# A change to a kernel

A Trainium2 kernel in raw Bass. Each change is traced through the code before it is run; then its result is given, and at the end why.

## The inputs

From the reference program:

~~~python
D_MODEL = 2048
BATCH = 1
SEQ = 256
DEPTH = 1
CTX_LEN = 256
GRID_W = 64
ATTN_HEADS = 8
ATTN_HEAD_DIM = 64
ATTN_VALUE_DIM = 2 * ATTN_HEAD_DIM
ATTN_WIDTH = ATTN_HEADS * ATTN_VALUE_DIM
QK_WIDTH = 2 * ATTN_HEADS * ATTN_HEAD_DIM
ROPE_THETA = 10000.0
Q_BLOCK = 128
POOL_WINDOWS = (2, 4, 8, 16)
POOL_GROUPS = len(POOL_WINDOWS)
POOL_WIDTH = D_MODEL // 2
POOL_GROUP_DIM = POOL_WIDTH // POOL_GROUPS
N_BRANCHES = 2
D_FF = 4 * D_MODEL
EPS = 1e-6
Q_OFF = 0
K_OFF = Q_OFF + QK_WIDTH
V_OFF = K_OFF + QK_WIDTH
P_OFF = V_OFF + ATTN_WIDTH
G_OFF = P_OFF + POOL_WIDTH
IN_WIDTH = G_OFF + N_BRANCHES * D_MODEL
DEPTH_2 = 2
N_MIXERS = 3
HEAD_DIM = 64
ROPE_DIM = HEAD_DIM // 4
ROPE_THETA_2 = 500000.0
NORM_EPS = 1e-5
A_HEADS = D_MODEL // HEAD_DIM
A_KV_HEADS = A_HEADS // 8
A_GROUP = A_HEADS // A_KV_HEADS
A_WIDTH = A_HEADS * HEAD_DIM
A_KV_WIDTH = A_KV_HEADS * HEAD_DIM
A_IN = 2 * A_WIDTH + 2 * A_KV_WIDTH
A_WINDOW = 128
A_QBLOCK = 128
B_HEADS = D_MODEL // HEAD_DIM
def setup_inputs(seed=0):
    out = dict(first_inputs(seed))
    for name, value in second_inputs(seed + 1).items():
        if name != "x":
            out[name + "_2"] = value
    return out
def setup_inputs(seed=0):
    import zlib
    import numpy as np
    out = dict(_drawn_inputs(seed))
    spreads = {}
    factors = {'q_norm_w': 4.414,
     'k_norm_w': 3.638,
     'lambda_q1': 8.0,
     'lambda_q2': 3.935,
     'norm_w_2': 8.0,
     'final_norm_w_2': 2.784,
     'a_sinks_2': 8.0,
     'b_cmp_k_pos_2': 8.0,
     'b_cmp_k_w1_2': 3.632,
     'b_cmp_k_w2_2': 3.637,
     'b_cmp_v_pos_2': 6.603}
    for name, (base, spread) in spreads.items():
        noise = np.random.default_rng([zlib.crc32(name.encode()), seed]).standard_normal(out[name].shape)
        drawn = base * np.exp(spread * noise) if base else spread * noise
        out[name] = __import__('jax').numpy.asarray(drawn.astype(out[name].dtype))
    for name, factor in factors.items():
        out[name] = (out[name] * factor).astype(out[name].dtype)
    return out
~~~

## The kernel

This version passes the check below. Parts that the changes do not touch are left out, as marked.

~~~python
from contextlib import ExitStack
import concourse.bass as bass
import concourse.mybir as mybir
import numpy as np
F32, F32R, I32 = mybir.dt.float32, mybir.dt.float32r, mybir.dt.int32
ACT = mybir.ActivationFunctionType
ALU = mybir.AluOpType
AX = mybir.AxisListType
P = 128
D = 2048
KT = D // P
NW = 512
UK = 4
L = 256
T = L // P
# ... lines 16 to 19 left out
HD = 64
# ... lines 21 to 26 left out
PHASES = [("front", 32, 48), ("att", 32, 8), ("up", 16, 8), ("wo", 16, 4),
          ("mlp", 128, 48), ("a_in", 20, 5), ("a_z", 16, 4), ("a_out", 16, 4), ("b_att", 29, 8), ("b_z", 16, 4),
          ("b_out", 16, 4)]
UNIT, GROUP = {}, {}
UNITS = _g = 0
for _name, _nu, _ng in PHASES:
    UNIT[_name], GROUP[_name] = UNITS, _g
# ... lines 34 to 42 stand in the diff
CONDITIONS_FIRST = 8
CONDITIONS_AT = [n for quarter in FRONT_CONDITIONS for n in quarter]
SUM = {"norm": 0, "gates": 32, "mlp": 48}
# ... lines 46 to 65 left out
BUILD = {}
_b = 0
for _name, _nb in BUILDS:
    BUILD[_name] = _b
# ... lines 70 to 73 left out
ROUNDS = 8
# ... lines 75 to 84 left out
def plus(base, step, i):
    return base if i is None else base + step * i
def dit_kernel(nc, a, out):
    ctx = ExitStack()
    sb = lambda n, s, d=F32: ctx.enter_context(nc.sbuf_tensor(n, s, d))
    sem = lambda n: ctx.enter_context(nc.semaphore(n))
    v3 = lambda ap, n: ap.rearrange("p (t n) -> p t n", n=n)
    raw = sb("raw", [P, 4, UK, NW])
    whi = sb("whi", [P, 2, UK, NW], F32R)
    wlo = sb("wlo", [P, 2, UK, NW], F32R)
    xhi = sb("xhi", [P, KT, L], F32R)
    xlo = sb("xlo", [P, KT, L], F32R)
    with nc.sbuf_tensor("hhi", [P, 8, L], F32R) as hhi, nc.sbuf_tensor("hlo", [P, 8, L], F32R) as hlo:
        pass
    qkv = sb("qkv", [P, 10240])
    with nc.sbuf_tensor("front", [P, 8192], F32), nc.sbuf_tensor("ghi", [P, KT, L], F32R) as ghi, \
            nc.sbuf_tensor("glo", [P, KT, L], F32R) as glo:
        pass
    with nc.sbuf_tensor("front2", [P, 12288], F32), nc.sbuf_tensor("chi", [P, 4, L], F32R) as chi, \
            nc.sbuf_tensor("clo", [P, 4, L], F32R) as clo:
        pass
    arena = sb("arena", [P, 16384])
    res, rows, big = arena[:, 0:4096], arena[:, 4096:8192], arena[:, 8192:16384]
# ... lines 108 to 116 left out
    silu_c = sb("silu_c", [P, 2, KT])
# ... lines 118 to 206 left out
    acc = ctx.enter_context(nc.psum_tensor("acc", [P, 4, NW], F32))
# ... lines 208 to 212 left out
    hi_ready, lo_ready = sem("hi_ready"), sem("lo_ready")
# ... lines 214 to 216 left out
    hi_rounded, xt_ready = sem("hi_rounded"), sem("xt_ready")
# ... lines 218 to 237 left out
    squared, res_done, norm_ready = (sem(n) for n in ("squared", "res_done", "norm_ready"))
# ... lines 239 to 241 left out
    masks_in, roped, dup_ready, norm_set = (sem(n) for n in ("masks_in", "roped", "dup_ready", "norm_set"))
# ... lines 243 to 254 left out
    def front_destination(p):
        b, rows = FRONT_PRODUCTS[p // 12][p % 12]
        name, j = FRONT[b]
        return front_out[name, rows][:, :, j * NW:(j + 1) * NW]
    def front_done(eng, p):
        (quarter, n) = divmod(p, 12)
        b, rows = FRONT_PRODUCTS[quarter][n]
# ... lines 262 to 282 left out
    def _(sp):
# ... lines 284 to 325 left out
        for quarter in range(4):
# ... lines 327 to 358 left out
        for t, half, through, n in ((0, 0, final_act, 1), (0, 1, final_act, 2), (1, 0, final_dve, 1), (1, 1, final_act, 3)):
# ... lines 360 to 364 left out
    def _(pool):
        pool.memset(neghalf[:, :], -0.5).then_inc(half_set, 1)
        first = [
# ... lines 368 to 425 left out
        at = ATTN["a"]
# ... lines 427 to 453 left out
    def _(act):
# ... lines 455 to 457 left out
        def split_halves(first, n, i=None, per=0, loads=0):
            loads = loads or per
            for k, half in ((h // 2, h % 2) for h in range(first, first + n)):
                if k < UNITS:
                    n = LOAD_OF_UNIT[k]
                    if half == 0:
                        act.wait_ge(raw_in[n % 4], plus(16 * (n // 4 + 1), 4 * loads, i))
                    if k >= 2:
                        act.wait_ge(units_used, plus(2 * k - 3 + half, 2 * per, i))
                    on = slice(half * UK // 2, (half + 1) * UK // 2)
                    act.activation(whi[:, k % 2, on], raw[:, n % 4, on], ACT.Copy).then_inc(hi_ready, 1)
        def split(u, n, i=None, per=0, loads=0):
            split_halves(2 * u, 2 * n, i, per, loads)
        def group_done(last, i=None, per=0):
            act.wait_ge(units_used, plus(2 * last + 2, 2 * per, i))
        def banks(g):
            return acc[:, 2 * (g % 2):2 * (g % 2) + 2, :]
        def build(g, k, dst, scale=None, shift=None, i=None, per=0):
            bank = turn[:, g % 2, :]
            act.wait_ge(turned, plus(g + 1, per, i))
            out2 = dst[:, k:k + 2, :].rearrange("p k n -> p (k n)")
            if scale is None:
                act.activation(out2, bank, ACT.Copy).then_inc(hi_rounded, 1)
            elif shift is None:
                for n in range(2):
                    ins = act.activation(dst[:, k + n, :], bank[:, n * L:(n + 1) * L], ACT.Copy, scale=scale(k + n))
                ins.then_inc(hi_rounded, 1)
            else:
                if g % 8 >= 2:
                    act.wait_ge(xt_ready, g - 1)
# ... lines 488 to 491 left out
                act.activation(out2, mtmp[:, g % 2, :], ACT.Copy).then_inc(hi_rounded, 1)
# ... lines 493 to 509 left out
        def copy_front_condition(m):
            act.wait_ge(cond_used, 4 * m + 4)
            act.wait_ge(modcol_ready, 1 + m)
            act.activation(modrow1, aux[:, 0, :], ACT.Copy).then_inc(modrow_ready, 1)
        def front_build(n):
            quarter, rows, pair = n // 4, n // 2 % 2, n % 2
            scale, shift = ((scale_x, shift_x), (scale_ctx, shift_ctx))[rows]
            dst = (xhi[:, 4 * quarter + 2 * pair:4 * quarter + 2 * pair + 2, :], chi[:, 2 * pair:2 * pair + 2, :])[rows]
            act.wait_ge(turned, n + 1)
            act.wait_ge(cond_ready, quarter + 1)
            if n >= 2:
                act.wait_ge(xt_ready, n - 1)
            if rows:
                act.wait_ge(units_used, 16 * quarter)
            for c in range(2):
                kt = 4 * quarter + 2 * pair + c
                ins = act.activation(mtmp[:, n % 2, c * L:(c + 1) * L], turn[:, n % 2, c * L:(c + 1) * L], ACT.Identity,
                                     scale=scale[:, kt:kt + 1], bias=shift[:, kt:kt + 1])
            link(ins)
            act.activation(dst.rearrange("p k n -> p (k n)"), mtmp[:, n % 2, :], ACT.Copy).then_inc(hi_rounded, 1)
# ... lines 530 to 541 left out
        for quarter in range(4):
            for b in range(8):
                u = 8 * quarter + b
                products = [12 * quarter + p for p, (c, _) in enumerate(FRONT_PRODUCTS[quarter]) if c == b]
                if quarter == 0 and len(products) == 2 and b != 3:
                    take_product(products[0])
                if (quarter, b) == (0, 2):
# ... lines 549 to 554 stand in the diff
                if (quarter, b) == (0, 1):
                    act.wait_ge(ctx_in, 16)
                    for i in range(T, 2 * T):
                        first_squares(i)
                if quarter and b == 1:
# ... lines 560 to 566 stand in the diff
                            front_build(4 * (quarter + 1) + n)
                if quarter == 1 and b == 0:
# ... lines 569 to 578 left out
        u0, g0 = UNIT["att"], GROUP["att"]
# ... lines 580 to 596 left out
        for h in range(HEADS1):
            act.wait_ge(slab_turned, 1 + (h + 1))
            act.activation(slabT, aux_flat[:, 0:768], ACT.Copy).then_inc(slabT_ready, 1)
            def exponentials(t):
                act.wait_ge(max1, plus(t + 1, T, h))
# ... lines 602 to 605 left out
            def copy_probs(t):
                act.wait_ge(attn_turned, plus(t + 1, T, h))
                act.activation(probT, aux[:, 0, :], ACT.Copy).then_inc(attnT_ready, 1)
            def copy_output(t):
                act.wait_ge(head_out, plus(t + 1, T, h))
                act.activation(orow[:, t, :], acc[:, 2, 0:VD], ACT.Copy).then_inc(head_sq, 1)
# ... lines 612 to 637 left out
                build(BUILD["mix"] + g, mix_tile(2 * g), ghi, lambda k: 0.5)
        u0 = UNIT["up"]
# ... lines 640 to 644 left out
        def squares(n, group, junk, tiles=range(T)):
            cols = slice(n * NW, (n + 1) * NW)
            for t in tiles:
                if len(tiles) == 1 and t == 0:
                    act.wait_ge(first_rows_added, 1 if group < GROUP["mlp"] else 2)
# ... lines 650 to 653 left out
        def build_rows(g, t, k, dst):
            act.wait_ge(turned, BUILD["mlp"] + g + 1)
            if g >= 2:
                act.wait_ge(xt_ready, BUILD["mlp"] + g - 1)
# ... lines 658 to 662 left out
            act.activation(dst[:, k:k + 4, t * P:(t + 1) * P], v3(mtmp[:, g % 2, :], P), ACT.Copy).then_inc(hi_rounded, 1)
# ... lines 664 to 670 left out
        u0 = 2 * UNIT["mlp"]
# ... lines 672 to 684 left out
        def quarter(e, u0, b0, loads=16):
# ... lines 686 to 721 left out
        quarter(None, UNIT["mlp"] + 7 * 16, BUILD["hidden"] + 7 * 4)
# ... lines 723 to 726 left out
            act.wait_ge(norm_turned, n + 1)
            act.activation(at["norm"], aux[:, 1, 0:L], ACT.Copy).then_inc(norm_copied, 1)
        u0 = UNIT["a_in"]
        for g in range(5):
            if g == 0:
                split(u0 + 2, 1)
                for n in (6, 7):
                    build(BUILD["a"] + n, 2 * n, xhi, norm_a)
                mean_squares()
                split(u0 + 3, 3)
            else:
                split(u0 + 4 * g + 2, 3)
                copy_turned("a_k" if g == 1 else f"a_q{g - 2}")
                if g == 1:
                    copy_norm(0, ATTN["a"])
                split(u0 + 4 * g + 5, 1)
            group_done(u0 + 4 * g + 3)
            if g == 0:
                act.wait_ge(norm_ready, 1)
# ... lines 746 to 748 left out
        def attention(name):
            at = ATTN[name]
            slots, s0, r0, z0 = at["slots"], at["slot0"], at["round0"], at["group0"]
            ns = ROUNDS * slots
            first = 2 * UNIT[at["z"]]
# ... lines 754 to 773 left out
            def gate_tanhs(g):
                act.wait_ge(acc_freed, GROUP[at["z"]] + g + 1)
                act.wait_ge(taken, r0 + 2 * g)
                act.activation(at["gate"], at["half"][g], ACT.Tanh).then_inc(gate_tanh, 1)
# ... lines 778 to 807 left out
        u0, g0 = UNIT["b_att"], GROUP["b_att"]
# ... lines 809 to 868 left out
        for t in range(T):
# ... lines 870 to 872 left out
            for half in range(t, 2):
                part = rows3[:, t, half * W1:(half + 1) * W1]
                act.activation(part, part, ACT.Copy, scale=rstd[:, t:t + 1]).then_inc(final_act, 1)
    @block.vector
    def _(dve):
# ... lines 878 to 880 left out
        def split_halves(first, n, i=None, per=0):
            for k, half in ((h // 2, h % 2) for h in range(first, first + n)):
                if k < UNITS:
                    on = slice(half * UK // 2, (half + 1) * UK // 2)
                    dve.wait_ge(hi_ready, plus(2 * k + 1 + half, 2 * per, i))
                    dve.tensor_tensor(wlo[:, k % 2, on], raw[:, LOAD_OF_UNIT[k] % 4, on], whi[:, k % 2, on].bitcast(F32), ALU.subtract)\
                       .then_inc(lo_ready, 1)
        def split(u, n, i=None, per=0):
            split_halves(2 * u, 2 * n, i, per)
# ... lines 890 to 893 left out
        def build(g, k, hi, lo, scale=None, shift=False, i=None, per=0):
# ... lines 895 to 919 left out
        def first_norm(t0):
            dve.wait_ge(rstd_ready, t0 // T + 1)
            for i in range(t0, t0 + T):
                part = arena[:, i * D:(i + 1) * D]
# ... lines 924 to 942 left out
        def front_build(n):
            to = 2 * (n % 2) + (0 if n // 2 % 2 else 4 * (n // 4))
            hi, lo = (chi, clo) if n // 2 % 2 else (xhi, xlo)
            dve.wait_ge(hi_rounded, n + 1)
            flat = lambda x: x[:, to:to + 2, :].rearrange("p k n -> p (k n)")
            dve.tensor_tensor(flat(lo), mtmp[:, n % 2, :], flat(hi).bitcast(F32), ALU.subtract).then_inc(xt_ready, 1)
# ... lines 949 to 980 left out
        halves = lambda x: x.rearrange("p s (c f two d) -> p s c f two d", c=2, f=2, two=2)
# ... lines 982 to 1001 left out
        def sum_rows(total, c, k, tiles, i=None):
            n = LOAD_OF_SUM[c]
            if tiles[0] == 0:
                dve.wait_ge(raw_in[n % 4], plus(16 * (n // 4 + 1), 80, i))
            for kk in tiles:
                kt = UK * k + kk
# ... lines 1008 to 1014 left out
            if tiles[-1] == UK - 1:
                ins.then_inc(cond_summed, 1)
                dve.wait_ge(cond_summed, plus(c + 1, 4, i))
# ... lines 1018 to 1026 left out
        front_build(0)
        split_halves(0, 1)
        front_build(1)
        split_halves(1, 3)
        for quarter in range(4):
# ... lines 1032 to 1050 stand in the diff
                    finish_slab(None)
                    dve.wait_ge(norm_columns, 8)
# ... lines 1053 to 1072 left out
        u0 = UNIT["att"]
# ... lines 1074 to 1077 left out
        def head(h, i, squares=True, last=False):
            def maximum(t):
                dve.wait_ge(scores1, plus(t + 1, T, h))
                link(dve.tensor_reduce(lam[:, 0:2], turn[:, :, :], AX.X, ALU.max), i)
                dve.tensor_scalar(lam[:, 0:2], lam[:, 0:2], -(HD ** -0.5), None, ALU.mult).then_inc(max1, 1)
            def probabilities(t):
                dve.wait_ge(exp1, 1 + (plus(t + 1, T, h)))
# ... lines 1085 to 1088 left out
            def output(t):
                root = RMS["att1"] + (2 if last else 3) + t
                dve.wait_ge(head_sq, 1 + (plus(t + 1, T, h)))
# ... lines 1092 to 1094 left out
                dve.wait_ge(rstd_ready, plus(root, 3, h))
# ... lines 1096 to 1119 left out
            if squares:
                dve.wait_ge(slab_turned, 1 + plus(2, 1, h))
# ... lines 1122 to 1138 left out
        def add_condition(b):
# ... lines 1140 to 1142 left out
            part = (ga_b, gm_b)[b // 4][:, (b % 4) * NW:(b % 4 + 1) * NW]
            dve.tensor_tensor(part, aux[:, 1 if b < 4 else b % 2, :], part, ALU.add).then_inc(modcol_taken, 1)
        def build_mix(i):
            for g in (2 * i, 2 * i + 1):
                build(BUILD["mix"] + g, mix_tile(2 * g), ghi, glo, lambda k: 0.5)
# ... lines 1148 to 1201 left out
        def norm_rows(t, n):
            part = slice(n * NW, (n + 1) * NW)
            dve.wait_ge(rstd_ready, RMS["mlp"] + t + 1)
            dve.tensor_scalar(rows3[:, t, part], res3[:, t, part], rstd[:, t:t + 1], None, ALU.mult).then_inc(normed, 1)
        def build_rows(g, t, k):
            tok = slice(t * P, (t + 1) * P)
            dve.wait_ge(hi_rounded, BUILD["mlp"] + g + 1)
            dve.tensor_tensor(xlo[:, k:k + 4, tok], v3(mtmp[:, g % 2, :], P), xhi[:, k:k + 4, tok].bitcast(F32), ALU.subtract)\
               .then_inc(xt_ready, 1)
# ... lines 1211 to 1215 left out
        split_halves(2 * UNIT["mlp"], 1)
        norm_rows(0, 2)
        norm_rows(0, 3)
# ... lines 1219 to 1227 stand in the diff
        split_halves(2 * UNIT["mlp"] + 3, 1)
        build_rows(2, 1, 0)
# ... lines 1230 to 1232 left out
        for g in range(4, 8):
            build(BUILD["mlp"] + g, 2 * g, xhi, xlo, shift=True)
# ... lines 1235 to 1238 left out
        def quarter(e, u0, g0, b0, s0, last=False, conditions=False):
# ... lines 1240 to 1244 left out
            def square(n):
                dve.wait_ge(acc_freed, plus(g0 + n + 1, 6, e))
                part = hid[:, :, n * NW:(n + 1) * NW]
                dve.tensor_tensor(part, part, part, ALU.mult).then_inc(squared, 1)
# ... lines 1249 to 1268 left out
            for n in range(4):
# ... lines 1270 to 1279 left out
                part = yacc[:, :, cols]
                if n == 0:
                    dve.wait_ge(zeroed, 1)
                dve.tensor_tensor(part, banks(n), part, ALU.add).then_inc(acc_freed, 1)
                if last:
                    dve.wait_ge(modcol_taken, 1 + CONDITIONS1 + 8)
                    dve.wait_ge(acc_freed, g0 + 2 + n + 1)
                    link(dve.tensor_tensor(part, part, bc(gm_b[:, cols].unsqueeze(1), [P, T, NW]), ALU.mult))
                    dve.tensor_tensor(res3[:, :, cols], res3[:, :, cols], part, ALU.add).then_inc(res_done, 1)
            if not last:
                split(u0 + 18, 1, e, 16)
        def norms(n, root):
# ... lines 1292 to 1296 left out
            dve.tensor_scalar(norm_half[:, :], rstd[:, 0:T], 0.5, None, ALU.mult).then_inc(norm_ready, 1)
        with dve.Fori(0, 4) as e:
            end = looped(12, 4)
            quarter(e, UNIT["mlp"], GROUP["mlp"], BUILD["hidden"], 0, conditions=True)
            end()
# ... lines 1302 to 1312 stand in the diff
            cos, sin = (bc(w[:, :, :].unsqueeze(2), shape) for w in (ropc, rops))
            tmp = [r[:, 0:T * n_heads * ROT].rearrange("p (t h d) -> p t h d", t=T, d=ROT) for r in rope_t]
# ... lines 1315 to 1321 left out
        def twice(src):
            src = src.rearrange("p t (g d) -> p t g d", g=KVG)
            dve.tensor_copy(kdup[:, :, :, 0:HD], src)
            dve.tensor_copy(kdup[:, :, :, HD:P], src).then_inc(dup_ready, 1)
        def spread_norm(at):
            dve.tensor_copy(at["norm_w"], bc(norm_half.unsqueeze(2), [P, T, P])).then_inc(norm_set, 1)
        spread_norm(ATTN["a"])
        dve.wait_ge(acc_freed, GROUP["a_in"] + 1)
        link(rotate(heads_of(kv_a[:, :, 0:256], KVG), KVG))
        twice(kv_a[:, :, 0:256])
        dve.tensor_scalar(sinks[:, :], sinks[:, :], -1.0, None, ALU.mult).then_inc(sinks_set, 1)
        dve.wait_ge(sinks_set, 1)
        split(UNIT["a_in"] + 6, 4)
        for i in range(4):
            dve.wait_ge(acc_freed, GROUP["a_in"] + 2 + i)
# ... lines 1337 to 1340 left out
        def attention(name):
            at = ATTN[name]
            slots, s0, r0, z0 = at["slots"], at["slot0"], at["round0"], at["group0"]
            ns = ROUNDS * slots
            first = 2 * UNIT[at["z"]]
            gate3 = v3(at["gate"], L)
            def half_gate(g):
                group_done(UNIT[at["z"]] + 4 * g + 3)
                dve.wait_ge(norm_copied, z0 // KVG + 1)
                dve.tensor_tensor(v3(at["half"][g], L), acc[:, 2:4, :].rearrange("p b (c n) -> p (b c) n", c=2),
                                  bc(at["norm"].unsqueeze(1), [P, 4, L]), ALU.mult).then_inc(acc_freed, 1)
# ... lines 1352 to 1389 left out
            def outputs(n):
# ... lines 1391 to 1393 left out
                else:
                    dve.wait_ge(summed, s0 + slots * (n + 1))
                dve.wait_ge(gated, r0 + n)
                dve.tensor_tensor(v3(at["o"][n], P), v3(aux[:, n % 2, :], P), gate3[:, :, t * P:(t + 1) * P], ALU.mult)                   .then_inc(taken, 1)
            def outputs_low(n):
                g, t = divmod(n, T)
                tiles, tok = slice(4 * g, 4 * g + 4), slice(t * P, (t + 1) * P)
                dve.wait_ge(o_hi, r0 + n + 1)
                dve.tensor_tensor(glo[:, tiles, tok], v3(at["o"][n], P), ghi[:, tiles, tok].bitcast(F32), ALU.subtract)                   .then_inc(gated, 1)
# ... lines 1403 to 1422 left out
                dve.tensor_tensor(sc, sc, bc(cmp_s.unsqueeze(2), [P, HG, NC]), ALU.mult).then_inc(cmp_weighed, 1)
# ... lines 1424 to 1431 stand in the diff
                    outputs_low(n - 3 // slots - 1)
                if 1 <= q <= ns:
                    weigh(q - 1)
                if q < ns and n % T == 1 and i == 1:
                    gate(n // T)
                if i == 2 % slots and n >= 2 // slots + 1:
                    outputs(n - 2 // slots - 1)
                if name == "b" and i == 0 and n < ROUNDS:
                    compressed_maxima(n)
                elif name == "b" and q == ns:
                    dve.wait_ge(cmp_scored, ROUNDS + 1)
                    dve.tensor_copy(cmp_pT, aux[0:HG * NC, 0, P:2 * P]).then_inc(cmp_pT_ready, 1)
# ... lines 1444 to 1454 stand in the diff
            part = res3[:, tiles, n * NW:(n + 1) * NW]
            return dve.tensor_tensor(part, banks(GROUP[name] + n)[:, tiles], part, ALU.add)
        dve.wait_ge(masks_in, 16)
        attention("a")
        for i in range(3, 16):
            split(UNIT["a_out"] + i + 2, 1)
            for g in NEXT_ROWS.get(i, ()):
# ... lines 1462 to 1540 left out
    @block.tensor
    def _(pe):
# ... lines 1543 to 1562 stand in the diff
            for t in range(T):
                for k, tiles in ((2, (0, 1, 2, 3)), (3, (0, 1)), (3, (2, 3))):
                    if between is not None and (t, k, tiles[0]) == (T - 1, 3, 2):
                        between()
                    mm = multiply(u + k - 2, k, 4, bank0, 0, hi, lo, tiles=tiles, tile=tile, rows=(t,), used=t == T - 1)
                if t == 0:
                    mm.then_inc(first_rows_done, 1)
        def product(u0, g, k_units, k_first=0, hi=xhi, lo=xlo, built=None, i=None, per=0, g_count=0, g_per=0):
# ... lines 1571 to 1579 stand in the diff
            for kk in range(UK):
                kt = UK * k + kk
                mm = pe.matmul(bank[32 * kk:32 * (kk + 1), :], cflat[:, 2 * kt:2 * kt + 32], raw[:, n % 4, kk],
                               start=k == 0, stop=k == 3, tile_position=(0, 32 * kk))
            mm.then_inc(cond_used, 1)
        def front_condition(c):
            if c % 4 == 0:
                pe.wait_ge(modrow_ready, c // 4)
            condition(c, c % 4, aux[:, 0, :])
# ... lines 1589 to 1594 left out
        def norm_column(g, columns):
            pe.wait_ge(cond_summed, 4 * g + 4)
            pe.wait_ge(modcol_taken, 1 + columns)
# ... lines 1598 to 1601 left out
        def front_rows(n):
            quarter, src, pair = n // 4, (res3, rows3)[n // 2 % 2], n % 2
            if n >= 2:
                pe.wait_ge(xt_ready, n - 1)
            for k in range(2):
                for t in range(T):
                    kt = 4 * quarter + 2 * pair + k
                    mm = pe.transpose(turn[:, n % 2, k * L + t * P:k * L + (t + 1) * P], src[:, t, kt * P:(kt + 1) * P], ident[:, :])
            mm.then_inc(turned, 1)
        def turn_rows(name, src, pairs=range(8), i=None, per=0, ready=None):
            for g in pairs:
# ... lines 1613 to 1615 left out
                if n >= 2:
                    pe.wait_ge(xt_ready, plus(n - 1, per, i))
                for k in range(2):
                    for t in range(T):
                        mm = pe.transpose(turn[:, n % 2, k * L + t * P:k * L + (t + 1) * P],
# ... lines 1621 to 1633 stand in the diff
                        turn_rows(build, src, (4 + kk,), ready=ready)
        def turned_groups(name, count, build, src):
            first_group(name, build, src)
            product(UNIT[name] + 4, GROUP[name] + 1, 4, built=built(build), g_count=GROUP[name] + 1)
            groups(name, count // 2 - 1, first=2, build=build)
        def groups(name, turns, first=0, build=None):
# ... lines 1640 to 1660 left out
        next_condition, columns = 8, 2
        for p, (quarter, (b, rows)) in enumerate((q, x) for q in range(4) for x in FRONT_PRODUCTS[q]):
# ... lines 1663 to 1665 left out
            for part in range(2):
                pe.wait_ge(xt_ready, 4 * quarter + 2 * rows + part + 1)
                hi, lo, k_first = (chi, clo, 0) if rows else (xhi, xlo, 4 * quarter)
                mm = multiply(u, 0, 1, 2 * (p % 2), k_first, hi, lo, tiles=(2 * part, 2 * part + 1), used=rows == shared)
            if shared and rows == 0:
                mm.then_inc(shared_done, 1)
            if (b, rows) == ((1, 0) if quarter else (3, 0)):
                if quarter == 0:
# ... lines 1674 to 1679 stand in the diff
                if (b, rows) == (6, 0):
                    front_columns(2 * (quarter + 1) + 1)
# ... lines 1682 to 1691 stand in the diff
                pe.wait_ge(pool_in, 16)
                pe.wait_ge(acc_freed, 12 * quarter + 2)
                for n in range(2 * (b - 3), 2 * (b - 3) + 2):
                    if n >= 2:
                        pe.wait_ge(pooled_copied, n - 1)
                    else:
                        pe.wait_ge(xt_ready, BUILD["mix"])
# ... lines 1699 to 1705 left out
        u0, g0 = UNIT["att"], GROUP["att"]
# ... lines 1707 to 1713 left out
        def pool_product(g):
            if g == 0:
                pe.wait_ge(pool_in, 32)
                pe.wait_ge(acc_freed, g0)
# ... lines 1718 to 1724 left out
        for h in range(HEADS1):
            def fill(k):
                if k == 0:
                    pe.wait_ge(acc_freed, g0 + h - (h == 0))
                multiply(u0 + k, k, 4, 0, i=h, per=4)
            def scores(t):
                pe.wait_ge(exp1, 1 + (plus(t, T, h)))
# ... lines 1732 to 1735 left out
            def turn_probs(t):
                pe.wait_ge(attn1, plus(t + 1, T, h))
# ... lines 1738 to 1740 left out
            def output(t):
                pe.wait_ge(attnT_ready, plus(t + 1, T, h))
                pe.wait_ge(head_sq, 1 + plus(t, T, h))
# ... lines 1744 to 1771 left out
        u0, g0 = UNIT["up"], GROUP["up"]
# ... lines 1773 to 1780 left out
        for i in range(4):
            for k in range(4):
                if k % 2 == 0:
                    pe.wait_ge(acc_freed, g0 + 2 * i + k // 2 - 1)
# ... lines 1785 to 1793 left out
        u0, g0 = UNIT["wo"], GROUP["wo"]
        for n in range(4):
# ... lines 1796 to 1802 stand in the diff
                if k == 3 and n == 0 or k == 1 and n > 1:
                    sum_rows(max(n, 1))
        def turn_tiles(g, t, k):
            pe.wait_ge(normed, 4 + 4 * t + k // 4 + 1)
            pe.wait_ge(xt_ready, BUILD["mlp"] + g - 1)
            for n in range(4):
                mm = pe.transpose(turn[:, g % 2, n * P:(n + 1) * P], rows3[:, t, (k + n) * P:(k + n + 1) * P], ident[:, :])
            mm.then_inc(turned, 1)
# ... lines 1811 to 1839 stand in the diff
            def hidden(pairs):
                turn_rows(b0, hid, pairs, i=e, per=4,
                          ready=lambda g: pe.wait_ge(squared, plus(s0 + g // 2 + 1, 2, e)))
            if first:
# ... lines 1844 to 1846 left out
            pe.wait_ge(acc_freed, plus(g0, 6, e))
            for k in range(4):
                multiply(u0 + 4 + k, k, 4, 2, i=e, per=16)
                if last and k in (0, 3):
                    for b in (4, 5) if k == 0 else (6, 7):
                        sum_rows(b)
# ... lines 1853 to 1865 stand in the diff
                    for tiles in ((0, 1), (2, 3)):
                        multiply(u0 + 8 + 2 * n + k, k, 2, 2 * (n % 2), 0, hhi, hlo, e, 16, tiles=tiles)
                        if last and k == 1 and tiles[0] == 0:
                            turn_rows("a", res3, (2 * n - 2, 2 * n - 1), ready=lambda g: pe.wait_ge(res_done, g // 2 + 1))
        quarter(None, u0, g0, BUILD["hidden"], 0, first=True)
# ... lines 1871 to 1888 left out
            mm.then_inc(norm_turned, 1)
        u0, g0 = UNIT["a_in"], GROUP["a_in"]
# ... lines 1891 to 1900 stand in the diff
                    turn_norm(0, ATTN["a"])
                if g >= 2 and k == 2:
                    turn_queries("a", g - 2)
        def multiply_gate(u, k, tiles):
            for kk in tiles:
                if kk % 2 == 0:
                    pe.wait_ge(hi_ready, 2 * u + 1 + kk // 2)
                kt = UK * k + kk
                w_hi, w_lo = whi[:, u % 2, kk], wlo[:, u % 2, kk]
                for w, x in ((w_hi, xhi), (w_hi, xlo), (w_lo, xhi)):
                    if w is w_lo and kk % 2 == 0:
                        pe.wait_ge(lo_ready, 2 * u + 1 + kk // 2)
# ... lines 1913 to 1918 left out
        def multiply_out(name, i, tiles=range(UK)):
            n, k = OUT_ORDER[i]
            multiply(UNIT[name] + i, k, 4, 2 * ((GROUP[name] + n) % 2), 0, ghi, glo, tiles=tiles)
        def attention(name):
            at = ATTN[name]
            slots, s0, r0, z0 = at["slots"], at["slot0"], at["round0"], at["group0"]
            ns = ROUNDS * slots
            def fill(half):
                u, part = divmod(half, 2)
                tiles = (0, 1) if part == 0 else (2, 3)
# ... lines 1929 to 1997 left out
            def compressed_outputs(n):
                pe.wait_ge(cmp_pT_ready, n + 1)
                pe.wait_ge(v_wide_ready, n // T + 1)
                for j in range(4):
                    mm = pe.matmul(aux[:, n % 2, j * P:(j + 1) * P], v_wide[:, j * P:(j + 1) * P], cmp_pT, start=False, stop=True,
                                   skip_group_check=True)
                mm.then_inc(round_summed, 1)
            def outputs_of(q):
                outputs(q)
                if name == "b" and q % slots == slots - 1:
                    compressed_outputs(q // slots)
# ... lines 2009 to 2015 left out
            fill(3)
# ... lines 2017 to 2030 stand in the diff
                if name == "b" and i == slots - 1:
                    compressed(n)
            fill(36)
            outputs_of(ns - 2)
            turn_probs(ns - 1)
            fill(37)
            outputs_of(ns - 1)
            pe.wait_ge(topped, 4 * (s0 + ns))
# ... lines 2039 to 2046 left out
        through = lambda g: pe.wait_ge(acc_freed, GROUP["a_out"] + g // 2 + 1)
# ... lines 2048 to 2050 left out
                turn_rows("b", res3, NEXT_ROWS[i], ready=through)
        u0, g1 = UNIT["b_att"], GROUP["b_att"]
# ... lines 2053 to 2061 stand in the diff
        pe.wait_ge(acc_freed, g0 + 2)
        gates_bank = 2 * ((g0 + 3) % 2)
        u = u0 + 12
        for kt in range(KT):
            if kt % 8 == 0:
                pe.wait_ge(lo_ready, 2 * u + 1 + kt // 8)
# ... lines 2068 to 2107 left out
        pe.wait_ge(xt_ready, BUILD["b"] + 8)
        pe.wait_ge(zeroed, 3)
        for u in range(16):
            if u % 4 == 0:
                pe.wait_ge(acc_freed, g0 + 4 + u // 4 - 1)
# ... lines 2113 to 2125 left out
def shape_constants():
# ... lines 2127 to 2132 left out
    for g, w in enumerate((2, 4, 8, 16)):
        for t in range(L):
            lo, hi = max(t - w // 2, 0), min(t + w - w // 2, L)
# ... lines 2136 to 2138 left out
    half = HD // 2
# ... lines 2140 to 2145 left out
        for tiles in (slice(0, 2), slice(2, 4)):
# ... lines 2147 to 2189 left out
~~~

## The check

Each version is built for the chip and then run in the instruction-level simulator with its race detector on. The run must end, and the outputs must be finite and agree with the reference within bounds. A version can fail by a data race, a semaphore race, a deadlock, NaN or inf, wrong values, a read of memory that it has not written, or a refusal by the build. The simulator fills memory that was never written with NaN and refuses most reads of bytes that still belong to an earlier tile.

## Change 1, to the kernel above

~~~diff
--- before.py
+++ after.py
@@ -34,9 +34,10 @@
     UNITS, _g = UNITS + _nu, _g + _ng
 FRONT = [("u", 0), ("u", 1), ("k", 0), ("k", 1), ("q", 0), ("q", 1), ("v", 0), ("v", 1)]
 FRONT_COLS = {"q": 0, "k": W1, "v": 2 * W1, "u": 3 * W1}
-FRONT_CONDITIONS = ((0, 1, 2, 1, 2, 2, 1, 1), (1, 1, 1, 1, 1, 1, 1, 1), (1, 1, 1, 1, 1, 1, 0, 0))
-CONDITION_DONE, COLUMNS_AT = (3, 1, 1), (4, 2, 2)
-FRONT_SUMS = ((0, 0, 1, 1, 0, 0, 2, 2), (0, 0, 2, 2, 0, 0, 2, 2), (0, 0, 2, 2, 0, 0, 2, 2), (1, 1, 2, 2, 1, 1, 2, 0))
+EARLY_CONDITIONS = {2: 1, 3: 3}
+FRONT_CONDITIONS = ((0, 4, 1, 1, 1, 1, 1, 1), (1, 1, 1, 1, 1, 1, 1, 1), (1, 1, 1, 1, 1, 1, 0, 0))
+COLUMNS_AT = 2
+FRONT_SUMS = ((0, 0, 2, 0, 0, 0, 2, 2), (0, 0, 2, 2, 0, 0, 2, 2), (0, 0, 2, 2, 0, 0, 2, 2), (1, 1, 2, 2, 1, 1, 2, 0))
 BY_BLOCK = [(b, rows) for b, (name, _) in enumerate(FRONT) for rows in range(2 if name in "kv" else 1)]
 FRONT_PRODUCTS = [[(0, 0), (1, 0), (2, 0), (3, 0), (2, 1), (3, 1)] + BY_BLOCK[6:]] + 3 * [BY_BLOCK]
 CONDITIONS1 = 8
@@ -549,6 +550,7 @@
                     take_product(products[0] + 1)
                     for n in range(2):
                         front_build(2 + n)
+                    copy_front_condition(2)
                 split(u + 2, 1)
                 if quarter == 0:
                     take_product(products[-1])
@@ -560,7 +562,7 @@
                     for n in range(2):
                         front_build(4 * quarter + 2 + n)
                 if quarter < 3:
-                    if b in (CONDITION_DONE[quarter], 5):
+                    if b == 5 or quarter and b == 1:
                         copy_front_condition(2 * (quarter + 1) + (b == 5))
                     if b == 6:
                         for n in range(2):
@@ -1032,19 +1034,18 @@
             for b in range(8):
                 products = [12 * quarter + p for p, (c, _) in enumerate(FRONT_PRODUCTS[quarter]) if c == b]
                 sums = FRONT_SUMS[quarter][b]
-                if quarter < 3 and b == COLUMNS_AT[quarter] + 1:
+                if quarter < 3 and b == COLUMNS_AT + 1:
                     take_front_condition(2 * (quarter + 1))
                 if (quarter, b) == (0, 2):
                     first_mean(T)
                     first_norm(T)
+                    for n in range(2):
+                        front_build(2 + n)
                 norm_summed = sum_for_norm(min(sums, 1))
                 if quarter and len(products) == 2:
                     add_product(products[0])
                 if quarter < 3 and b == 6:
                     take_front_condition(2 * (quarter + 1) + 1)
-                if (quarter, b) == (0, 2):
-                    for n in range(2):
-                        front_build(2 + n)
                 if (quarter, b) == (3, 7):
                     dve.wait_ge(pooled, 4)
                     rotate(0, None, RMS["att1"] + 1)
@@ -1219,9 +1220,8 @@
         group_done(UNIT["wo"] + 15)
         add_rows(1).then_inc(acc_freed, 1)
         build_rows(0, 0, 0)
-        split_halves(2 * UNIT["mlp"] + 1, 1)
         mean_of_blocks(1, 4 + 4 * T, EPS1)
-        split_halves(2 * UNIT["mlp"] + 2, 1)
+        split_halves(2 * UNIT["mlp"] + 1, 2)
         norm_rows(1, 0)
         build_rows(1, 0, 4)
         norm_rows(1, 1)
@@ -1302,11 +1302,12 @@
         with dve.Fori(0, 3) as e:
             quarter(e, UNIT["mlp"] + 4 * 16, GROUP["mlp"] + 4 * 6, BUILD["hidden"] + 4 * 4, 8)
         quarter(None, UNIT["mlp"] + 7 * 16, GROUP["mlp"] + 7 * 6, BUILD["hidden"] + 7 * 4, 14, last=True)
-        split(UNIT["a_in"] + 2, 1)
+        split_halves(2 * UNIT["a_in"] + 4, 3)
         for g in (6, 7):
             build(BUILD["a"] + g, 2 * g, xhi, xlo, norm_a)
+        split_halves(2 * UNIT["a_in"] + 7, 1)
         norms(1, RMS["a"])
-        split(UNIT["a_in"] + 3, 3)
+        split(UNIT["a_in"] + 4, 2)
         def rotate(x, n_heads, i=None):
             x1, x2 = x[:, :, :, 0:ROT], x[:, :, :, ROT:2 * ROT]
             shape = [P, T, n_heads, ROT]
@@ -1424,8 +1425,7 @@
             split_halves(first + 4, 4)
             for q in range(ns + 4):
                 n, i = divmod(q, slots)
-                if q < ns and n % T == 1 and i == 0:
-                    half_gate(n // T)
+                last_of_gate = q < ns and n % T == 0 and i == slots - 1
                 if q < ns:
                     maxima(q)
                 if i == 3 % slots and n >= 3 // slots + 1:
@@ -1444,11 +1444,15 @@
                 if name == "b" and i == 1 and n < ROUNDS:
                     compressed_weights(n)
                 if q < ns:
-                    split_halves(first + 8 + at["halves"] * q, at["halves"])
+                    split_halves(first + 8 + at["halves"] * q, at["halves"] - last_of_gate)
                 elif q == ns:
                     split_halves(first + 8 + at["halves"] * q, 1)
+                if last_of_gate:
+                    half_gate(n // T)
                 if 1 <= q <= ns:
                     copy_probs(q - 1)
+                if last_of_gate:
+                    split_halves(first + 7 + at["halves"] * (q + 1), 1)
                 if q == ns:
                     split_halves(first + 9 + at["halves"] * q, 1)
         def add_output(name, n, tiles=slice(0, T)):
@@ -1543,20 +1547,28 @@
         for signal, n in ((modcol_ready, 1), (slab_turned, 1)):
             pe.sem_inc(signal, n)
         def multiply(u, k, k_units, bank0, k_first=0, hi=xhi, lo=xlo, i=None, per=0, tiles=range(UK), used=True, tile=lambda kt: kt,
-                     rows=range(T)):
-            for kk in tiles:
-                if kk % 2 == 0:
-                    pe.wait_ge(hi_ready, plus(2 * u + 1 + kk // 2, 2 * per, i))
-                kt = k_first + UK * k + kk
-                w_hi, w_lo = whi[:, u % 2, kk], wlo[:, u % 2, kk]
-                for x, w in ((hi, w_hi), (lo, w_hi), (hi, w_lo)):
-                    if w is w_lo and kk % 2 == 0:
-                        pe.wait_ge(lo_ready, plus(2 * u + 1 + kk // 2, 2 * per, i))
-                    for t in rows:
-                        mm = pe.matmul(acc[:, bank0 + t, :], x[:, tile(kt), t * P:(t + 1) * P], w,
-                                       start=kt == k_first and x is hi and w is w_hi,
-                                       stop=kt == k_first + UK * k_units - 1 and w is w_lo, skip_group_check=True)
-                if kk % 2 == 1 and used:
+                     rows=range(T), rounded=None):
+            for half in range(2):
+                pair = [kk for kk in tiles if kk // 2 == half]
+                if not pair:
+                    continue
+                if pair[0] % 2 == 0:
+                    pe.wait_ge(hi_ready, plus(2 * u + 1 + half, 2 * per, i))
+                if rounded is not None:
+                    pe.wait_ge(hi_rounded, rounded)
+                for x, w in ((hi, whi), (lo, whi), (hi, wlo)):
+                    if w is wlo and pair[0] % 2 == 0:
+                        pe.wait_ge(lo_ready, plus(2 * u + 1 + half, 2 * per, i))
+                    if x is lo and rounded is not None:
+                        pe.wait_ge(xt_ready, rounded)
+                        rounded = None
+                    for kk in pair:
+                        kt = k_first + UK * k + kk
+                        for t in rows:
+                            mm = pe.matmul(acc[:, bank0 + t, :], x[:, tile(kt), t * P:(t + 1) * P], w[:, u % 2, kk],
+                                           start=kt == k_first and x is hi and w is whi,
+                                           stop=kt == k_first + UK * k_units - 1 and w is wlo, skip_group_check=True)
+                if pair[-1] % 2 == 1 and used:
                     mm.then_inc(units_used, 1)
             return mm
         def last_units(u, bank0, hi, lo, tile=lambda kt: kt, between=None):
@@ -1571,9 +1583,7 @@
             if g_count >= 2:
                 pe.wait_ge(acc_freed, plus(g_count - 1, g_per, i))
             for k in range(k_units):
-                if built is not None:
-                    built(k)
-                multiply(u0 + k, k, k_units, 2 * (g % 2), k_first, hi, lo, i, per)
+                multiply(u0 + k, k, k_units, 2 * (g % 2), k_first, hi, lo, i, per, rounded=None if built is None else built(k))
         def condition(c, k, bank):
             n = LOAD_OF_COND[c]
             pe.wait_ge(raw_in[n % 4], 16 * (n // 4 + 1))
@@ -1621,13 +1631,13 @@
                                           src[:, t, (2 * g + k) * P:(2 * g + k + 1) * P], ident[:, :])
                 mm.then_inc(turned, 1)
         def built(name, i=None, per=0):
-            return lambda k: pe.wait_ge(xt_ready, plus(BUILD[name] + 2 * k + 2, per, i))
+            return lambda k: plus(BUILD[name] + 2 * k + 2, per, i)
         def first_group(name, build, src, hi=xhi, lo=xlo, ready=None):
             g = GROUP[name]
             turn_rows(build, src, range(4), ready=ready)
             pe.wait_ge(acc_freed, g - 1)
             for k in range(4):
-                built(build)(k)
+                pe.wait_ge(xt_ready, built(build)(k))
                 for kk in range(UK):
                     multiply(UNIT[name] + k, k, 4, 2 * (g % 2), 0, hi, lo, tiles=(kk,))
                     if k == 0:
@@ -1674,6 +1684,10 @@
                     pe.wait_ge(normed, 2 * T)
                 for n in range(2):
                     front_rows(4 * quarter + 2 + n)
+            if quarter == rows == 0:
+                for _ in range(EARLY_CONDITIONS.get(b, 0)):
+                    front_condition(next_condition)
+                    next_condition += 1
             if rows == 0 and (quarter, b) in SUM_COLUMNS:
                 norm_column(SUM_COLUMNS[quarter, b], columns)
             if quarter < 3:
@@ -1682,10 +1696,10 @@
                     front_rows(4 * (quarter + 1))
                     front_rows(4 * (quarter + 1) + 1)
                 if rows == shared:
-                    if b == COLUMNS_AT[quarter]:
+                    if b == COLUMNS_AT:
                         front_columns(2 * (quarter + 1))
-                    columns = 2 * (quarter + 1) + (b >= COLUMNS_AT[quarter]) + (b >= 6)
-                    for _ in range(FRONT_CONDITIONS[quarter][b]):
+                    columns = 2 * (quarter + 1) + (b >= COLUMNS_AT) + (b >= 6)
+                    for _ in range(FRONT_CONDITIONS[quarter][b] if (quarter, b) != (0, 1) else 0):
                         front_condition(next_condition)
                         next_condition += 1
             elif rows == shared and b in (3, 4):
@@ -1796,7 +1810,7 @@
             pe.wait_ge(acc_freed, g0 + n - 1)
             for k in range(4 if n < 3 else 2):
                 if n == 0:
-                    built("mix")(k)
+                    pe.wait_ge(xt_ready, built("mix")(k))
                 multiply(u0 + 4 * n + k, k, 4, 2 * ((g0 + n) % 2), 0, ghi, glo, tile=mix_tile)
                 if n == 0 and k == 0:
                     turn_mix(3)
@@ -1811,29 +1825,25 @@
         last_units(u0 + 14, 2 * ((g0 + 3) % 2), ghi, glo, mix_tile, between=lambda: turn_tiles(0, 0, 0))
         u0, g0 = UNIT["mlp"], GROUP["mlp"]
         def first_columns():
-            def part(t, k, tiles):
-                multiply(u0 + k, k, 4, 2 * (g0 % 2), tiles=tiles, rows=(t,), used=t == 1)
+            def part(t, k, tiles, rounded=None):
+                multiply(u0 + k, k, 4, 2 * (g0 % 2), tiles=tiles, rows=(t,), used=t == 1, rounded=rounded)
             def turn_pair(g):
                 turn_rows("mlp", rows3, (g,), ready=lambda g: pe.wait_ge(normed, 8 + g // 2 + 1))
             turn_tiles(1, 0, 4)
             pe.wait_ge(acc_freed, g0 - 1)
-            pe.wait_ge(xt_ready, BUILD["mlp"] + 1)
-            part(0, 0, range(UK))
+            part(0, 0, range(UK), BUILD["mlp"] + 1)
             turn_tiles(2, 1, 0)
-            pe.wait_ge(xt_ready, BUILD["mlp"] + 2)
-            part(0, 1, (0, 1))
+            part(0, 1, (0, 1), BUILD["mlp"] + 2)
             turn_tiles(3, 1, 4)
             part(0, 1, (2, 3))
             for k in range(2):
-                pe.wait_ge(xt_ready, BUILD["mlp"] + 3 + k)
                 for n in range(2):
-                    part(1, k, (2 * n, 2 * n + 1))
+                    part(1, k, (2 * n, 2 * n + 1), BUILD["mlp"] + 3 + k if n == 0 else None)
                     if (k, n) != (1, 0):
                         turn_pair(4 + k + n)
             for k in (2, 3):
-                built("mlp")(k)
                 for n in range(2):
-                    multiply(u0 + k, k, 4, 2 * (g0 % 2), tiles=(2 * n, 2 * n + 1))
+                    multiply(u0 + k, k, 4, 2 * (g0 % 2), tiles=(2 * n, 2 * n + 1), rounded=built("mlp")(k) if n == 0 else None)
                     if (k, n) == (2, 0):
                         turn_pair(7)
         def quarter(e, u0, g0, b0, s0, first=False, last=False):
@@ -1853,13 +1863,11 @@
                 if k in (1, 2):
                     hidden((k - 1,))
             pe.wait_ge(acc_freed, plus(g0 + 1, 6, e))
-            pe.wait_ge(xt_ready, plus(b0 + 2, 4, e))
             for tiles in ((0, 1, 2), (3,)):
-                multiply(u0 + 8, 0, 2, 0, 0, hhi, hlo, e, 16, tiles=tiles)
+                multiply(u0 + 8, 0, 2, 0, 0, hhi, hlo, e, 16, tiles=tiles, rounded=plus(b0 + 2, 4, e) if tiles[0] == 0 else None)
                 if tiles[0] == 0:
                     hidden((2, 3))
-            pe.wait_ge(xt_ready, plus(b0 + 4, 4, e))
-            multiply(u0 + 9, 1, 2, 0, 0, hhi, hlo, e, 16)
+            multiply(u0 + 9, 1, 2, 0, 0, hhi, hlo, e, 16, rounded=plus(b0 + 4, 4, e))
             for n in range(1, 4):
                 pe.wait_ge(acc_freed, plus(g0 + 1 + n, 6, e))
                 for k in range(2):
@@ -1891,10 +1899,8 @@
         for g in range(5):
             pe.wait_ge(acc_freed, g0 + g - 1)
             for k in range(4):
-                if g == 0:
-                    built("a")(k)
-                multiply(u0 + 4 * g + k, k, 4, 2 * (g % 2))
-                if g == 0 and k == 0:
+                multiply(u0 + 4 * g + k, k, 4, 2 * (g % 2), rounded=built("a")(k) if g == 0 else None)
+                if g == 0 and k == 1:
                     turn_rows("a", res3, (6, 7), ready=lambda g: pe.wait_ge(res_done, 4))
                 if g == 1 and k == 2:
                     turn_keys("a_k", 1)
@@ -2017,14 +2023,11 @@
             pe.wait_ge(flat_copied, FLAT[name + "_q3"] + 1)
             for q in range(ns):
                 n, i = divmod(q, slots)
-                new_gate = n % T == 1 and i == 0
-                if new_gate:
-                    outputs_of(q - 2)
                 for half in range(at["halves"]):
                     fill(4 + at["halves"] * q + half)
                 if q + 1 < ns:
                     scores(q + 1)
-                if q >= 2 and not new_gate:
+                if q >= 2:
                     outputs_of(q - 2)
                 if q >= 1:
                     turn_probs(q - 1)
@@ -2053,9 +2056,7 @@
         for n in range(3):
             pe.wait_ge(acc_freed, g1 + n - 1)
             for k in range(4):
-                if n == 0:
-                    built("b")(k)
-                multiply(u0 + 4 * n + k, k, 4, 2 * ((g1 + n) % 2))
+                multiply(u0 + 4 * n + k, k, 4, 2 * ((g1 + n) % 2), rounded=built("b")(k) if n == 0 else None)
                 if n == 0 and k == 0:
                     turn_rows("b", res3, (6, 7), ready=through)
         g0 = g1
~~~

### Trace

1. The hunks in order.
- Tables: quarter 0 conditions become (0,4,1,1,1,1,1,1), with EARLY_CONDITIONS {2:1,3:3}, COLUMNS_AT 2 and sums (0,0,2,0,0,0,2,2).
- ACT front: `copy_front_condition(2)` moves to (0,2); its old condition changes.
- DVE front: the first take moves to b=3, and `front_build(2..3)` goes ahead of the norm sums.
- DVE mlp entry: half 1 is split after `mean_of_blocks`.
- DVE a_in: halves 4..6, builds 6,7, half 7, norms, units 4,5.
- DVE attention: `half_gate` moves to the end of the preceding slot, and one split is deferred.
- PE `multiply`: order within a pair, and `rounded` with waits on hi_rounded and xt_ready; `built` now returns a count.
- PE front: early conditions. PE mix: the wait written out in its old place; mlp, quarter, a_in, b_att: waits moved. PE attention: `outputs_of` always comes after the fills.

2. Condition totals. Old quarter 0: 0+1+2+1+2+2+1+1=10. New table: 0+4+6=10. PE executes 1 (b=2) + 3 (b=3) early, skips the (0,1) entry, then one each for b=2..7: 10. The numbers are 8 at (2,0); 9,10,11 at (3,0); 12 at (2,1); 13 at (3,1); 14, 15, 16, 17 after. Quarter 1 starts at 18 as before. Nothing is lost or doubled.

3. Does the ACT copy of m=2 at (0,2) deadlock? It waits for cond_used 12, that is condition 11 after product (3,0). Product (3,0) needs unit 3, which ACT split at b=1 through `split(u + 2, 1)`. `front_rows(2..3)` precede the early conditions 9..11 and need `normed` 2T from DVE's first_norm. Product 3 needs its banks freed from product 1, which ACT took at b=1. ACT holds unit 4 back behind the copy, but unit 4 needs unit 2's units_used, which only comes from (2,1). PE reaches (2,1) with chi from the builds just before the copy. Condition 12 needs modrow_ready 3, the copy itself. `modcol_ready` 1+2=3 is the initial increment plus two earlier columns. No circle.

4. Can the four raw slots jam, since conditions 8..11 are listed at b=1? Condition 8 is consumed after (2,0), freeing its slot even if unit 3 is the next load; 9..11 free after (3,0). DVE's sums at b=2 may sit behind those slots, and (3,0) needs normed from DVE: first_norm(T) precedes the sums, and front_build(2..3) now does too. With the old order a sum waiting on a slot would still sit after first_norm. The exact load list and SUM_COLUMNS are in left-out lines; the printed order supports it. Norm sums through b=6 total 4 in both tables (1+1+2, 2+0+2).

5. Does taking condition 2 at b=3 outrun its columns? front_columns(2) runs at (2,1), before condition 12. It needs the copy, already issued by ACT, and no DVE work of b=3 or later is visible in its chain. In quarters 1 and 2, `quarter and b == 1`, COLUMNS_AT 2 and take at 3 equal the old values.

6. `multiply` flags. For kt=k_first the first matmul per t is hi×whi with start; kk=1 follows without start in the same bank, then lo×whi, then hi×wlo. The Trainium skill's PSUM page says a start clears the bank's written bits, so one start per bank ahead of everything is what is needed; that holds. Stop lands on kk=3 with wlo. For tiles (0,1,2) then (3,): pairs [0,1], [2], then [3]; increments come after 1 and after 3, two per unit as before. For tiles=(1,) no wait is repeated, as the call for 0 took it. `w is whi` compares the tensor object itself, so identity holds.

7. Is hi_rounded an adequate guard for hi reads? Each ACT build increments it once, and DVE itself waits `hi_rounded, n + 1` for build n. Count BUILD+2k+2 covers groups 2k and 2k+1, that is four tiles of unit k. The xt_ready wait with the same number stands ahead of the first lo read. After `rounded = None` the later half reads tiles covered by the same counts. In first_columns the numbers are BUILD+1, +2, +3, +4 for (t,k) = (0,0), (0,1), (1,0), (1,1), matching builds 0..3. In `quarter`, plus(b0+2,4,e) and plus(b0+4,4,e) cover hhi tiles 0..3 and 4..7. Printed direct callers of `built(...)(k)` in first_group and wo were given an explicit wait; product passes it on.

8. mlp entry: PE's part(0,0) needs lo of half 1, now after mean_of_blocks(1). That mean needs token tile 1's squares, whose input add_rows(1) is already issued; turn_tiles(1,0,4) stands before part(0,0) and does not need the half. Halves 1 and 2 then 3 give the same set. No circle shows on visible lines.

9. a_in: DVE now waits for hi of half 7th-in-count (unit U+3, half 0) before builds 6,7. ACT produces it after build 6, build 7 and mean_squares. ACT's build with a scale and no shift waits only for `turned`. PE issues groups 6 and 7 after k=1, with xt_ready BUILD+5 and BUILD+6, which are builds 0..5 and not 6. ACT's whi for it needs units_used 2U+3, unit U+1 half 0: k=1 gives it. PE k=2 needs BUILD+6, and k=3 needs BUILD+8, both reachable. mean_squares is left out; nothing printed makes it wait on build 6 or 7 of DVE. Coverage: halves 4,5,6, then 7, then units 4,5, as before.

10. half_gate in "a": 2 halves, slots 2. At q=4g+1 PE fills 8g+6 and 8g+7, the last of gate g; half_gate(g) waits for exactly these. For g=0, q=1; g=3, q=13, fills 30,31. In "b": 1 half, slots 4, q=8g+3 fills 8g+7. Splits: "a" at q=4g+1 takes first+8g+10, then first+7+2(4g+2)=first+8g+11; "b" takes none, then first+8+q. No gap.

11. Can DVE waiting in half_gate starve those fills? They need PE iteration q-1 finished: turn_probs(q-2), fed by weigh(q-2) at DVE iteration q-1, and outputs_of(q-3), fed by copy_probs(q-3) at q-2. Lo of 8g+7 came earlier. The next slot's fill 8g+8 needs acc_freed from half_gate, which needs no outputs_of(q-2) of that slot: at "b" i=2, outputs(2g-1) needs outputs through 8g-1, made at PE iteration 8g+1. The `half` write moves only across copy_probs(q-1) and a split.

12. The front reorder and the ACT/DVE/PE chain in a_in are the riskiest. The newest access, PE reading xhi before xlo exists, closes by `pe.wait_ge(hi_rounded, rounded)`. Residual risk lies in left-out load tables and mean_squares. The forecast is that this version passes.

Verdict before the run: it passes the check (chance of passing: 85 in 100).

### Result

The version failed with a data race.

~~~text
RaceCondition: Single-core race (core 0)
READ(silu_c) without proper synchronization with prior op WRITE(silu_c) which is DVE instruction #1249, but this READ is only synchronized with DVE instructions through #1246.
Prior Instruction I-5846 : DVE TensorScalarPtr out=[dt.float32@silu_c_set+12:[[32, 128], [1, 2]]] in=[dt.float32@rstd_set:[[12, 128], [1, 2]], 0.5] op0=AluOpType.mult reverse0=False op1=AluOpType.bypass reverse1=False apply_transpose=False is_tensor_scalar_addr=False is_scalar_tensor_tensor=False is_tensor_tensor_scan=False negate_second_output=False  update:S[norm_ready]++1
Current Instruction I-5855 : DVE TensorCopy out=[dt.float32@qkv_set+7168:[[10240, 128], [1, 256]]] in=[dt.float32@silu_c_set+12:[[32, 128], [1, 2], [0, 128]]]  update:S[norm_set]++1
~~~

## Trying a fix

The message sets two DVE instructions against each other: #1249 (I-5846) writes `norm_half`, the input of the copy in `spread_norm`, and raises `norm_ready`. I-5855, the copy in `spread_norm(ATTN["a"])`, reads it synchronized only through #1246. No printed line between them waits for that write. Formerly `norms` preceded all of unit 3's splits. Their `lo_ready` let PE raise `units_used`, ACT then split unit 5, and DVE's `hi_ready` wait for unit 5 ordered the write indirectly. Change 1 puts `split_halves(2 * UNIT["a_in"] + 7, 1)`, unit 3's last half, before `norms`. Unit 5 needs only unit 3 used, so the chain ends before #1249. The copy needs its own completion wait. The update is named in the message and ACT also takes count 1, so `norm_ready` 1 serves and the new split order stays. The printed half-gate products keep their `norm_copied` wait.

~~~diff
--- before.py
+++ after.py
@@ -1327,4 +1327,5 @@
         def spread_norm(at):
             dve.tensor_copy(at["norm_w"], bc(norm_half.unsqueeze(2), [P, T, P])).then_inc(norm_set, 1)
+        dve.wait_ge(norm_ready, 1)
         spread_norm(ATTN["a"])
         dve.wait_ge(acc_freed, GROUP["a_in"] + 1)
~~~

The wait names the very increment carried by #1249, which is already issued ahead of it on DVE, so it orders the copy without closing a circle. No count or space changes. The remaining risk is a second fault hidden behind this one, chiefly in the attention part, where `half_gate` moved and left-out lines may have relied on its old place. The front had already run. Passing is likely. Chance of passing: 80 in 100.

The patched version passed the check.

The run confirms that the wait on `norm_ready` closes the reported race and that no further fault shows in this check; the patched version was not run on a chip. The patch cures the fault: it orders the read after the write it needs and keeps every reordering of the change. It gives up only DVE starting the copy and what follows before that write completes. Moving the last split of unit 3 back behind `norms` would likely also do, but takes back part of the change.

## Why change 1 failed

The rule, from the message, is that program order on DVE is not synchronization: there a read needs a wait or an explicit drain that covers the completion of the write. Before the change, ACT's `units_used` wait at 2k-3+half, with k = unit 5 and half 1, supplied it through the second split after `norms`.

The Trainium skill's VectorE page agrees that DRAIN is no read-after-write fence, but reports that one intervening DVE op removed the stale read in its measurement. Four splits stand between here, so a chip may well not show the fault; that is an observation, not an ordering to build on.

The trace in hindsight. Step 9 fell short by what it left out. It followed `hi_ready`, `units_used` and `xt_ready` for deadlock and coverage, ending "Coverage: halves 4,5,6, then 7, then units 4,5, as before." Coverage of the halves was the same, but their place relative to `norms` was not.

Step 12 then named the ACT/DVE/PE chain in a_in among the riskiest parts, but singled out only PE's `xhi` reads as the newest access, and left the residual risk to left-out lines. The unguarded DVE read is in printed code shortly after the a_in hunk, outside every hunk. The trace named no second fault, and the patched version passed with none showing.

To carry over. When a change moves an incrementing instruction across a write that a later instruction reads without its own wait, on the same engine too, recompute how far the indirect semaphore chain through the other engines reaches, and check that it still covers the write.
